# A change to a kernel

A Trainium2 kernel in raw Bass. Each change is traced through the code before it is run; then its result is given, and at the end why.

## The inputs

From the reference program:

~~~python
D_MODEL = 1024
BATCH = 1
SEQ = 512
DEPTH = 1
CHUNK = 64
Q_BLOCK = 128
POOL_WIDTH = D_MODEL // 2
POOL_WINDOWS = (2, 4, 8, 16)
N_POOL_GROUPS = len(POOL_WINDOWS)
POOL_GROUP = POOL_WIDTH // N_POOL_GROUPS
SB_HEAD_DIM = 64
SB_HEADS = (D_MODEL // 2) // SB_HEAD_DIM
SB_WIDTH = SB_HEADS * SB_HEAD_DIM
IN_WIDTH = POOL_WIDTH + 3 * SB_WIDTH
N_BRANCHES = 2
D_FF = 4 * D_MODEL
RMS_EPS = 1e-6
DEPTH_2 = 2
N_META = 16
N_A_LAYERS = DEPTH_2 // 2
N_B_LAYERS = DEPTH_2 - N_A_LAYERS
NORM_EPS = 1e-6
GDN_QK_HEADS = 8
GDN_V_HEADS = 16
GDN_DK = 128
GDN_DV = 128
GDN_CONV = 4
GDN_CHUNK = 64
GDN_QK_W = GDN_QK_HEADS * GDN_DK
GDN_V_W = GDN_V_HEADS * GDN_DV
GDN_CONV_W = 2 * GDN_QK_W + GDN_V_W
GDN_IN_W = GDN_CONV_W + GDN_V_W + 2 * GDN_V_HEADS
MLA_HEADS = 16
MLA_NOPE = 128
MLA_ROPE = 64
MLA_V = 128
MLA_Q_RANK = 256
MLA_KV_RANK = 128
MLA_QK = MLA_NOPE + MLA_ROPE
MLA_V_W = MLA_HEADS * MLA_V
MLA_IN_W = MLA_Q_RANK + MLA_V_W
ROPE_THETA = 10000.0
def setup_inputs(seed=0):
    out = dict(first_inputs(seed))
    for name, value in second_inputs(seed + 1).items():
        if name != "x":
            out[name + "_2"] = value
    return out
def setup_inputs(seed=0):
    import zlib
    import numpy as np
    out = dict(_drawn_inputs(seed))
    spreads = {}
    factors = {'pool_scale': 3.732,
     'b_gate': 8.0,
     'g_post_mix': 3.021,
     'g_pre_mlp': 3.278,
     'g_post_mlp': 3.426,
     'pre_norm_2': 2.696,
     'post_norm_2': 3.822,
     'gdn_out_norm_2': 5.064,
     'kv_norm_2': 5.725,
     'kv_latent_norm_2': 5.904,
     'mla_q_latent_norm_2': 8.0}
    for name, (base, spread) in spreads.items():
        noise = np.random.default_rng([zlib.crc32(name.encode()), seed]).standard_normal(out[name].shape)
        drawn = base * np.exp(spread * noise) if base else spread * noise
        out[name] = __import__('jax').numpy.asarray(drawn.astype(out[name].dtype))
    for name, factor in factors.items():
        out[name] = (out[name] * factor).astype(out[name].dtype)
    return out
~~~

## The kernel

This version passes the check below. Parts that the changes do not touch are left out, as marked.

~~~python
import concourse.bass as bass
import numpy as np
from concourse import mybir
from contextlib import ExitStack
F32 = mybir.dt.float32
FR = mybir.dt.float32r
BF16 = mybir.dt.bfloat16
ALU = mybir.AluOpType
ACT = mybir.ActivationFunctionType
AX = mybir.AxisListType
P = 128
D = 1024
KT = D // P
SEQ, META = 512, 16
T = META + SEQ
HALF = T // 2
PW = KT * P
RING = 4
AHEAD = 2
NG = 4
# ... lines 21 to 29 left out
P_BR = P_GATE + 8
P_OUT = P_BR + 8
P_FF = P_OUT + 8
P_GDN = P_FF + 64
P_KV = P_GDN + 64
# ... lines 35 to 41 stand in the diff
WIDTHS = (8, 4, 16, 8, 8, 8, 8, 8, 8, 8, 8, 1, 2, 1, 1, 16)
COL = {n: sum(WIDTHS[:i]) for i, n in enumerate(NAMES)}
NCOL = sum(WIDTHS)
(IDENT, TRI_U, NEG_TRI, NEG_ONES, ONES, MASK_SB, MASK_MLA, MEAN_D, MEAN_128, MEAN_256,
 NEG_TRIL_16, NEG_TRIU_16, META_LEVELS, LANE_LEVELS) = range(14)
# ... lines 47 to 76 left out
def build(nc, A, out):
    ctx = ExitStack()
    with ctx:
# ... lines 80 to 85 left out
        X = sb("x_res", KT * T)[:].rearrange("p (k t) -> p k t", k=KT)
# ... lines 87 to 121 left out
        F = sb("work", 9408)
        with nc.sbuf_tensor("y_split", [P, 2 * KT * T], FR) as yt:
            Y = yt[:].rearrange("p (h k t) -> p h k t", h=2, k=KT)
        OV = sb("ov", 2 * KT * T)
# ... lines 126 to 131 left out
        PS = ctx.enter_context(nc.psum_tensor("ps", [P, 8, 512], F32))
# ... lines 133 to 139 left out
        N2r = norm_scratch(OV, 0, SEQ)
# ... lines 141 to 172 left out
        accT = F[:, 0:KT * T].rearrange("p (k t) -> p k t", k=KT)
# ... lines 174 to 185 left out
        S = quad(OV, 7680)
# ... lines 187 to 211 left out
        qlat = tuple(v[:, 0:SEQ] for v in NK["tmp"])
        qsq = tuple(v[:, 0:SEQ] for v in NK["sq"])
        qrs = NK["sum"][:, 0:SEQ]
        ckv = AUX[:, 0:2 * T].rearrange("p (h t) -> p h t", h=2)
        cq = AUX[:, 2 * T:2 * T + 4 * SEQ].rearrange("p (h k t) -> p h k t", h=2, k=2)
# ... lines 217 to 222 left out
              OV[:, 912:1552].rearrange("p (c n) -> p c n", c=CHUNKS))
        rq = (OV[:, 528:1040], OV[:, 1040:1552])
        VT = OV[:, 1552:4112].rearrange("p (c n) -> p c n", c=CHUNKS)
        YM = yt[:, 4112:8208].rearrange("p (h k t) -> p h k t", h=2, k=4)
        mz = (qs_f[:, 0:SEQ], qs_f[:, SEQ:2 * SEQ], spare[:, 1280:1792], spare[:, 128:640])
# ... lines 228 to 233 stand in the diff
                sems[name] = ctx.enter_context(nc.semaphore(name))
            return sems[name]
        landed = [sem(f"landed{i}") for i in range(RING)]
        hi_ready = sem("hi_ready")
        lo_ready = sem("lo_ready")
        used = sem("panel_used")
        def mat(i, n=P):
            return mats[0:n, i, 0:n]
        def col(name, i=0, n=P):
            return cols[0:n, COL[name] + i:COL[name] + i + 1]
        def turn(p, i, length):
            return p if i is None else p + i * length
        def split_high(act, p, i=None, length=0):
            s = p % RING
            rounds = 16 * (p // RING + 1)
            act.wait_ge(landed[s], rounds if i is None else rounds + i * (16 * length // RING))
            if p >= RING:
                act.wait_ge(used, turn(p - RING + 1, i, length))
            act.activation(wsp[:, s, 0, :], raw[:, s, :], ACT.Copy).then_inc(hi_ready, 1)
        def split_low(pool, p, i=None, length=0):
            s = p % RING
            pool.wait_ge(hi_ready, turn(p + 1, i, length))
            pool.tensor_tensor(wsp[:, s, 1, :], raw[:, s, :], wsp[:, s, 0, :].bitcast(F32),
                               ALU.subtract).then_inc(lo_ready, 1)
        def mm3(pe, o, wh, wl, xh, xl, start, stop):
            pe.matmul(o, wh, xh, start=start, stop=False)
            pe.matmul(o, wh, xl, start=False, stop=False)
            return pe.matmul(o, wl, xh, start=False, stop=stop)
# ... lines 262 to 266 left out
        def panel(p, kt):
            s = p % RING
            c = slice(kt * P, (kt + 1) * P)
            return wsp[:, s, 0, c], wsp[:, s, 1, c]
        def tile_512(pe, p, b, x, i=None, length=0, x_ready=None, signal=True):
            pe.wait_ge(lo_ready, turn(p + 1, i, length))
# ... lines 273 to 277 left out
            last.then_inc(used, 1)
        def tile_T(pe, p, b, x, i=None, length=0, x_ready=None):
            pe.wait_ge(lo_ready, turn(p + 1, i, length))
# ... lines 281 to 284 left out
            last.then_inc(used, 1)
        NORMS = ["n1", "nA", "n2", "nB", "n3", "nC", "n4", "nD"]
        SPLITS = ["n1", "n2", "n3", "n4", "n5"]
        SCALED = ["n1", "n3"]
        ADDS = ["nA", "nB", "nC", "nD"]
        ON_PE = ["n2", "n3", "n4"]
        ON_DVE = ["n1", "nA", "nB", "nC", "nD"]
        def nth(tag, k, per=KT, among=NORMS):
            return per * among.index(tag) + k
        def split_ready(tag, k):
            return sem("norm_lo"), nth(tag, k, among=SPLITS)
        POOL_ADDS = (3, 5, 7)
        DVE_ADDS = (0, 1, 2, 4, 6)
        def added(tag, k):
            if k in POOL_ADDS:
                return sem("norm_added_pool"), nth(tag, POOL_ADDS.index(k) + 1, len(POOL_ADDS), among=ADDS)
            return sem("norm_added"), nth(tag, DVE_ADDS.index(k) + 1, len(DVE_ADDS), among=ADDS)
        def squares_read(tag, k):
            if tag in ON_PE:
                return sem("norm_acc"), nth(tag, k + 1, among=ON_PE)
            return sem("norm_sum"), nth(tag, max(1, k), KT - 2, among=ON_DVE)
        def norm_square(act, tag, src, N, kt, ready=None):
            if ready is not None:
                act.wait_ge(*ready(kt))
            if kt >= 2:
                act.wait_ge(*squares_read(tag, kt - 2))
            act.activation(N["sq"][kt % 2], src(kt), ACT.Square).then_inc(sem("norm_sq"), 1)
        def norm_squares(act, tag, src, N, ready=None):
            for kt in range(KT):
                norm_square(act, tag, src, N, kt, ready)
        def norm_sum_step(dve, tag, N, kt):
            dve.wait_ge(sem("norm_sq"), nth(tag, kt + 1))
            if kt > 1:
                dve.wait_ge(*squares_read(tag, kt - 1))
            dve.tensor_tensor(N["sum"], N["sq"][0] if kt == 1 else N["sum"], N["sq"][kt % 2],
                              ALU.add).then_inc(sem("norm_sum"), 1)
        def norm_sum(dve, tag, N):
            for kt in range(1, KT - 1):
                norm_sum_step(dve, tag, N, kt)
        def norm_mean(pe, tag, N, wide, b=4, m=MEAN_D):
            if tag in ON_PE:
                for kt in range(KT):
                    pe.wait_ge(sem("norm_sq"), nth(tag, kt + 1))
                    for a in range(2 if wide else 1):
                        w = HALF if wide else SEQ
                        last = pe.matmul(PS[:, b + a, 0:w], mat(m), N["sq"][kt % 2][:, a * w:(a + 1) * w],
                                         start=kt == 0, stop=kt == KT - 1)
                    last.then_inc(sem("norm_acc"), 1)
                return
            pe.wait_ge(*squares_read(tag, KT - 2))
            parts = ((b, slice(0, HALF)), (b + 1, slice(HALF, T))) if wide else ((b, slice(0, SEQ)),)
            for bank_, r in parts:
                pe.matmul(PS[:, bank_, 0:r.stop - r.start], mat(m), N["sum"][:, r], start=True, stop=False,
                          skip_group_check=True)
            pe.wait_ge(sem("norm_sq"), nth(tag, KT))
            for bank_, r in parts:
                last = pe.matmul(PS[:, bank_, 0:r.stop - r.start], mat(m), N["sq"][(KT - 1) % 2][:, r],
                                 start=False, stop=True, skip_group_check=True)
            last.then_inc(sem("norm_mean"), 1)
        def norm_rsqrt(act, tag, N, wide, b=4, to=None):
            if tag in ON_PE:
                act.wait_ge(*squares_read(tag, KT - 1))
            else:
                act.wait_ge(sem("norm_mean"), nth(tag, 1, 1, among=ON_DVE))
            src = acc2(b) if wide else PS[:, b, :]
            dst = two(N["rs"]) if wide else N["rs"]
            act.activation(dst, src, ACT.Ln, bias=col("eps")).then_inc(sem("norm_ln"), 1)
            act.wait_ge(sem("norm_ln"), nth(tag, 1, 1))
            act.activation(N["rs"] if to is None else to, N["rs"], ACT.Exp, scale=-0.5).then_inc(sem("norm_rs"), 1)
        def norm_apply(dve, tag, src, gain, N, lo_at, need=None):
            dve.wait_ge(sem("norm_rs"), nth(need or tag, 1, 1))
            for kt in range(KT + 1):
# ... lines 357 to 359 left out
                    dve.scalar_tensor_tensor(out=N["tmp"][kt % 2], in0=src(kt), scalar=col(gain, kt),
                                             in1=N["rs"], op0=ALU.mult, op1=ALU.mult)\
                       .then_inc(sem("norm_scaled"), 1)
                if kt:
                    dve.wait_ge(sem("norm_hi"), nth(tag, kt, among=SPLITS))
                    dve.tensor_tensor(lo_at(1, kt - 1), N["tmp"][(kt - 1) % 2],
                                      lo_at(0, kt - 1).bitcast(F32), ALU.subtract)\
                       .then_inc(sem("norm_lo"), 1)
        def norm_high(act, tag, N, at):
            for kt in range(KT):
                act.wait_ge(sem("norm_scaled"), nth(tag, kt + 1, among=SCALED))
                act.activation(at(0, kt), N["tmp"][kt % 2], ACT.Copy).then_inc(sem("norm_hi"), 1)
        def norm_add(dve, tag, src, gain, N, c, rs):
            dve.wait_ge(sem("norm_rs"), nth(tag, 1, 1))
            for kt in range(KT):
                if kt >= 2:
                    dve.wait_ge(*added(tag, kt - 2))
                dve.scalar_tensor_tensor(out=N["tmp"][kt % 2], in0=src(kt), scalar=col(gain, kt),
                                         in1=rs, op0=ALU.mult, op1=ALU.mult)\
                   .then_inc(sem("norm_branch"), 1)
                if kt in DVE_ADDS:
                    dve.wait_ge(sem("norm_branch"), nth(tag, kt + 1, among=ADDS))
                    dve.tensor_tensor(X[:, kt, c], X[:, kt, c], N["tmp"][kt % 2], ALU.add)\
                       .then_inc(sem("norm_added"), 1)
            dve.wait_ge(*added(tag, KT - 1))
        def gained_high(act, tag, kt, dst, src, gain, ready=None):
            if ready is not None:
                act.wait_ge(*ready)
            act.activation(dst, src, ACT.Copy, scale=col(gain, kt)).then_inc(sem("norm_hi"), 1)
        def gained_low(dve, tag, kt, dst, src, gain, hi):
            dve.wait_ge(sem("norm_hi"), nth(tag, kt + 1, among=SPLITS))
            dve.scalar_tensor_tensor(out=dst, in0=src, scalar=col(gain, kt), in1=hi.bitcast(F32),
                                     op0=ALU.mult, op1=ALU.subtract).then_inc(sem("norm_lo"), 1)
        def norm_add_odd(pool, tag, N, c):
            for kt in POOL_ADDS:
                pool.wait_ge(sem("norm_branch"), nth(tag, kt + 1, among=ADDS))
                pool.tensor_tensor(X[:, kt, c], X[:, kt, c], N["tmp"][1], ALU.add)\
                    .then_inc(sem("norm_added_pool"), 1)
        REAL, ALL = slice(META, T), slice(0, T)
# ... lines 399 to 423 left out
        def sigmoid(act, count, buf, out_ap):
            act.wait_ge(sem("sig_min"), count)
            act.activation(buf, buf, ACT.Ln, bias=1.0).then_inc(sem("sig_ln"), 1)
            act.wait_ge(sem("sig_ln"), count)
            act.activation(out_ap, buf, ACT.Exp, scale=-1.0).then_inc(sem("sigmoid"), 1)
        def carry_wait(pe, n):
            if n < P:
                pe.ldweights(mats_b[:, 0, :], tile_position=(0, 0))
        def joined(ap, l, odd):
            if len(ap.shape) == 2:
                return ap.rearrange("p (q two b) -> p q two b", two=2, b=2 ** l)[:, :, odd, :]
# ... lines 435 to 440 stand in the diff
            for q in range(4):
                sp.dma_start(X[:, 2 * q:2 * q + 2, META:T], A["x"][:, 2 * q:2 * q + 2, :]).then_inc(sem(f"x_in{q}"), 16)
            sp.dma_start(cols[:, :], A["cols"]).then_inc(sem("consts_in"), 16)
            sp.dma_start(mats[:, 0:NEG_TRIL_16, :], A["mats"][:, 0:NEG_TRIL_16, :]).then_inc(sem("consts_in"), 16)
            for p in range(RING):
                sp.dma_start(raw[:, p, :], A["w"][p]).then_inc(landed[p], 16)
            sp.dma_start(wp_raw, A["w_pool"]).then_inc(sem("small_in"), 16)
            sp.dma_start(wba_raw, A["w_ba"]).then_inc(sem("small_in"), 16)
            sp.dma_start(X[:, :, 0:META], A["meta"]).then_inc(sem("late_in"), 16)
            sp.dma_start(conv_w[:, :], A["conv"]).then_inc(sem("late_in"), 16)
            sp.dma_start(rows_ab[:, :], A["rows"]).then_inc(sem("late_in"), 16)
            sp.dma_start(mats[:, NEG_TRIL_16:NMAT, :], A["mats"][:, NEG_TRIL_16:NMAT, :])\
              .then_inc(sem("late_in"), 16)
            def refill(p, i=None, length=0):
                sp.wait_ge(lo_ready, turn(p + 1, i, length))
                src = A["w"][p + RING] if i is None else \
                    A["w"][bass.ds(i * length + (p + RING), 1)].rearrange("a p n -> p (a n)")
                sp.dma_start(raw[:, p % RING, :], src).then_inc(landed[p % RING], 16)
# ... lines 459 to 461 left out
            def gdn_group(g, first):
                def weights(j):
                    refill(turn(*gdn_panel(j, g)))
                def m_out(c):
                    sp.wait_ge(sem("g_m1"), gst(g, CHUNKS, ORDER.index(c) + 1))
                    if not first:
                        sp.wait_ge(sem("lanes_moved"), gst(g, ROWS_IN, 0))
# ... lines 469 to 477 left out
                if first:
                    sp.wait_ge(sem("ba_dve"), 7)
                    sp.dma_start(g_home.rearrange("a p t -> p a t"), decay_split.bitcast(F32))\
                      .then_inc(sem("rows_moved"), 16)
                    sp.wait_ge(sem("rows_moved"), 16)
# ... lines 483 to 490 left out
                sp.wait_ge(sem("lanes_moved"), gst(g, ROWS_IN, M_OUT))
                if not first:
                    sp.wait_ge(sem("g_t16"), gst(g, LATER, 0))
# ... lines 494 to 496 left out
                if g < NG - 1:
                    sp.wait_ge(sem("g_gr2"), gst(g, LATER, 0))
                    decays_in(g + 1)
                sp.wait_ge(sem("g_lane"), gst(g, LANE_OPS, LANE_OPS))
                sp.dma_start(w_home[0], lane_w).then_inc(sem("lanes_moved"), 16)
                sp.dma_start(w_home[1], lane_wt).then_inc(sem("lanes_moved"), 16)
                sp.wait_ge(sem("lanes_moved"), gst(g, ROWS_IN, W_OUT))
                for a, dst in enumerate((row_w, row_wt)):
                    sp.dma_start(dst.rearrange("p (a j) -> p a j", j=BLK),
# ... lines 506 to 508 left out
                    weights(j)
            gdn_groups(gdn_group)
            rest = STREAM - RING - (P_KV - RING)
            with sp.Fori(0, rest // RING) as i:
                for s in range(RING):
# ... lines 514 to 523 stand in the diff
                split_low(pool, p)
            with pool.Fori(0, (P_FF - P_PAIR) // RING) as i:
                for j in range(RING):
                    split_low(pool, P_PAIR + AHEAD + j, i, RING)
            norm_add_odd(pool, "nA", N1, REAL)
            pool.memset(F[:, 0:KT * SEQ], 0.0).then_inc(sem("acc_zero"), 1)
            with pool.Fori(0, (P_GDN - P_FF) // RING) as i:
                for j in range(RING):
                    split_low(pool, P_FF + AHEAD + j, i, RING)
            norm_add_odd(pool, "nB", N1, REAL)
            pool.memset(F[:, 0:KT * T], 0.0).then_inc(sem("acc_zero"), 1)
            def gdn_group(g, first):
                def low(j):
                    p, i, length = gdn_panel(j, g)
                    split_low(pool, p + AHEAD, i, length)
                w, wt = lane(lane_w), lane(lane_wt)
                def eliminate(k):
                    n = BLK - 1 - k
                    tmp = lane_tmp[:, 0:n * k].rearrange("p (i j) -> p i j", j=k)
# ... lines 543 to 548 left out
                    pool.tensor_tensor(below, below, tmp, ALU.subtract).then_inc(sem("g_lane"), 1)
# ... lines 550 to 580 left out
                if not first:
                    pool.wait_ge(sem("z_lo"), gst(g, 4, 0))
# ... lines 583 to 589 left out
                pool.tensor_tensor(TN[0][0:META, :, 0:META],
                                   mats[0:META, IDENT:IDENT + 1, 0:META].to_broadcast([META, HG, META]),
                                   C0[0][0:META, :, 0:META], ALU.subtract).then_inc(sem("g_t0"), 1)
# ... lines 593 to 601 left out
            for t in range(5):
                split_low(pool, P_KV - 4 + AHEAD + t)
            norm_add_odd(pool, "nC", NK, ALL)
            pool.memset(F[:, 0:KT * T], 0.0).then_inc(sem("acc_zero"), 1)
            for p in range(P_KV + AHEAD + 1, P_MLA + AHEAD):
                split_low(pool, p)
            def mla_group(g, first):
                for j in range(MLA_FIRST if first else 12):
# ... lines 610 to 618 stand in the diff
            norm_squares(act, "n1", lambda k: X[:, k, REAL], N1, ready=lambda k: (sem(f"x_in{k // 2}"), 16))
            act.wait_ge(sem("consts_in"), 32)
            act.activation(ones_r[:, 0, :], mats[:, NEG_TRI, :], ACT.Copy).then_inc(sem("const_act"), 1)
            act.activation(ones_r[:, 1, :], mats[:, NEG_ONES, :], ACT.Copy).then_inc(sem("const_act"), 1)
# ... lines 623 to 625 left out
            for p in range(AHEAD):
                split_high(act, p)
            norm_rsqrt(act, "n1", N1, False)
            norm_high(act, "n1", N1, hs(REAL))
# ... lines 630 to 636 left out
            def pool_front(g):
                act.wait_ge(used, P_U + g + 1)
# ... lines 639 to 646 left out
            def pool_back(g):
                act.wait_ge(sem("pool_scaled"), g + 1)
                act.activation(Y[:, 0, g, REAL], pool_r[g % 2], ACT.Copy).then_inc(sem("pool_y"), 1)
# ... lines 650 to 654 left out
            def pair(i, first=False):
                front = P_PAIR + 5 * i
                for j, dst in enumerate((qf, kf, vf)):
                    if j == 2 or not first and j:
                        split_high(act, front + AHEAD + j)
                    act.wait_ge(used, front + j + 1)
# ... lines 661 to 663 left out
                for j in range(2):
# ... lines 665 to 668 left out
                    for k in range(5):
                        if k < 4:
# ... lines 671 to 674 left out
                            act.activation(ab, PS[:, 7 - k, P * (3 - k):SEQ], ACT.Abs).then_inc(sem("att_abs"), 1)
                        if k:
                            c8, _, ab = step(k - 1)
                            act.wait_ge(sem("att_e"), c8)
                            act.activation(ab, ab, ACT.Ln, bias=1.0).then_inc(sem("att_ln"), 1)
                        if k < 4:
                            c8, _, ab = step(k)
                            act.wait_ge(sem("att_abs"), c8)
                            act.activation(ab, ab, ACT.Exp, scale=-1.0).then_inc(sem("att_e"), 1)
# ... lines 684 to 693 left out
                    if j == 0:
                        act.wait_ge(used, front + 4)
# ... lines 696 to 698 left out
                act.wait_ge(used, front + 5)
# ... lines 700 to 703 left out
                for j, b in enumerate((2, 3)):
                    r = slice(64 * j, 64 * j + 64)
                    act.activation(Y[r, 0, 4 + i, REAL], PS[r, b, :], ACT.Copy).then_inc(sem("o_hi"), 1)
# ... lines 707 to 712 left out
            for j in range(8):
# ... lines 714 to 716 left out
                act.wait_ge(used, P_GATE + j + 1)
# ... lines 718 to 797 left out
            def gdn_group(g, first):
# ... lines 799 to 820 left out
                    act.activation(two(l2r[t % 2]), acc2(6), ACT.Ln, bias=col("eps")).then_inc(sem("l2_ln"), 1)
                    act.wait_ge(sem("l2_ln"), c)
                    act.activation(l2r[t % 2], l2r[t % 2], ACT.Exp, scale=-0.5).then_inc(sem("l2_rs"), 1)
                def decays(c):
# ... lines 825 to 829 left out
                    for h in range(HG):
                        act.activation(e[:, h, :], PS[0:n, DECAY_BANK[c], h * P:h * P + n], ACT.Abs,
                                       scale=1.0 if c else -1.0,
                                       bias=smg[0:n, 2, c, h:h + 1]).then_inc(sem("g_eabs"), 1)
# ... lines 834 to 930 left out
                    act.activation(RO[:, :, 0:n], bank(2, n), ACT.Ln, bias=col("eps")).then_inc(sem("g_oln"), 1)
# ... lines 932 to 986 left out
            act.dma_start(X[:, 2:KT, :], x_home[:, 2:KT, :]).then_inc(sem("x_in1"), 16)
# ... lines 988 to 990 left out
            act.wait_ge(sem("g_gr2"), LATER * NG)
# ... lines 992 to 1001 left out
            act.activation(NK["sq"][0], rt[1], ACT.Square).then_inc(sem("lat_act"), 1)
            split_high(act, P_KV + 5)
            act.wait_ge(sem("lat_pe"), 1)
            act.activation(two(rt[0]), acc2(0), ACT.Ln, bias=col("eps")).then_inc(sem("lat_act"), 1)
            act.wait_ge(sem("lat_act"), 2)
            act.activation(rt[0], rt[0], ACT.Exp, scale=-0.5).then_inc(sem("lat_act"), 1)
            act.wait_ge(sem("lat_dve"), 6)
            act.activation(qsq[0], qlat[0], ACT.Square).then_inc(sem("lat_act"), 1)
            act.wait_ge(sem("lat_dve"), 7)
            act.activation(ckv[:, 0, :], rt[1], ACT.Copy).then_inc(sem("lat_act"), 1)
            act.activation(gate_rs, NK["rs"][:, META:T], ACT.Copy).then_inc(sem("lat_act"), 1)
            split_high(act, P_KV + 6)
            act.wait_ge(sem("lat_dve"), 9)
            act.activation(qsq[1], qlat[1], ACT.Square).then_inc(sem("lat_act"), 1)
            act.wait_ge(sem("lat_pe"), 2)
            act.activation(qrs, PS[:, 3, :], ACT.Ln, bias=col("eps")).then_inc(sem("lat_act"), 1)
            act.wait_ge(sem("lat_act"), 8)
            act.activation(qrs, qrs, ACT.Exp, scale=-0.5).then_inc(sem("lat_act"), 1)
# ... lines 1020 to 1023 left out
            def mla_group(g, first):
# ... lines 1025 to 1029 left out
                def exp_z(t):
# ... lines 1031 to 1033 left out
                    act.activation(mzsig, mz[t], ACT.Exp, scale=-1.0).then_inc(sem("sig_exp"), 1)
# ... lines 1035 to 1040 left out
                if not first:
                    for t in range(4):
                        act.activation(YM[:, 0, t, :], mz[t], ACT.Copy).then_inc(sem("z_hi"), 1)
                split_ahead(2)
                p, i, length = mla_panel(2, g)
                act.wait_ge(used, turn(p + 1, i, length))
# ... lines 1047 to 1051 left out
                for u in range(18):
# ... lines 1053 to 1064 left out
                    if 1 <= u <= 16 and u % 2 == 0:
# ... lines 1066 to 1069 left out
                        act.activation(PT[1][0:META, 0, :], PS[0:META, 3, 0:P], ACT.Copy)\
# ... lines 1071 to 1079 left out
                    if u in (3, 5, 7, 9):
                        sigmoid(act, nth_mz(g, (u - 3) // 2), mzsig, mzsig)
                    if u >= 2 and u % 2 == 0:
                        split_ahead(4 + u // 2)
            mla_loop(act, mla_group)
# ... lines 1085 to 1094 stand in the diff
                return ap.unsqueeze(2).to_broadcast([n, HG, w])
            def mat_h(i, n):
                return mats[0:n, i, 0:n].unsqueeze(1).to_broadcast([n, HG, n])
            def pairs(ap, n, w):
                return ap.unsqueeze(2).to_broadcast([n, 2, 2, w])
# ... lines 1100 to 1105 left out
            norm_sum(dve, "n1", N1)
# ... lines 1107 to 1189 left out
            for m in range(8):
                b = m % 2
                dve.wait_ge(used, P_BR + m + 1)
# ... lines 1193 to 1209 left out
            dve.wait_ge(sem("norm_rs"), nth("nA", 1, 1))
# ... lines 1211 to 1213 left out
                dve.scalar_tensor_tensor(out=N1["tmp"][k % 2], in0=mixf[:, k, :], scalar=col("g_post_mix", k),
                                         in1=N1["rs"], op0=ALU.mult, op1=ALU.mult)\
                   .then_inc(sem("norm_branch"), 1)
                if k in DVE_ADDS:
                    dve.wait_ge(sem("norm_branch"), nth("nA", k + 1, among=ADDS))
                    dve.tensor_tensor(X[:, k, REAL], X[:, k, REAL], N1["tmp"][k % 2], ALU.add)\
                       .then_inc(sem("norm_added"), 1)
# ... lines 1221 to 1225 left out
            dve.wait_ge(sem("norm_rs"), nth("n2", 1, 1))
# ... lines 1227 to 1233 left out
                    dve.scalar_tensor_tensor(out=relu[b], in0=PS[:, m % 4, :], scalar=0.0, in1=N1["rs"],
                                             op0=ALU.max, op1=ALU.mult).then_inc(sem("ff_relu"), 1)
# ... lines 1236 to 1483 left out
                       .then_inc(sem("z_lo"), 1)
# ... lines 1485 to 1490 left out
                        dve.wait_ge(sem("out_half"), gst(g, 4, m // 2 + 1 - 4))
# ... lines 1492 to 1563 left out
                    dve.wait_ge(sem("out_half"), 4 * (NG - 1) + m // 2 + 1)
# ... lines 1565 to 1573 left out
            dve.wait_ge(sem("norm_rs"), nth("nC", 1, 1))
# ... lines 1575 to 1577 left out
                dve.scalar_tensor_tensor(out=NK["tmp"][k % 2], in0=accT[:, k, :], scalar=col("post_norm_0", k),
                                         in1=NK["rs"], op0=ALU.mult, op1=ALU.mult)\
                   .then_inc(sem("norm_branch"), 1)
                if k in DVE_ADDS:
                    dve.wait_ge(sem("x_in1" if k > 1 else "x_in0"), 32)
                    dve.wait_ge(sem("norm_branch"), nth("nC", k + 1, among=ADDS))
                    dve.tensor_tensor(X[:, k, :], X[:, k, :], NK["tmp"][k % 2], ALU.add).then_inc(sem("norm_added"), 1)
# ... lines 1585 to 1589 left out
            dve.memset(tiny[:, 8:9], 0.0).then_inc(sem("m_add"), 8)
# ... lines 1591 to 1593 left out
            dve.wait_ge(sem("norm_rs"), nth("n4", 1, 1))
            dve.tensor_tensor(two(rt[1]), acc2(0), two(NK["rs"]), ALU.mult).then_inc(sem("lat_dve"), 1)
# ... lines 1596 to 1603 left out
            dve.tensor_tensor(krope, rk[0], NK["rs"], ALU.mult).then_inc(sem("lat_dve"), 1)
            def scaled_latent(t):
                dve.wait_ge(used, P_KV + 3 + t + 1)
                dve.tensor_tensor(qlat[t], PS[:, 6 + t, :], NK["rs"][:, META:T], ALU.mult).then_inc(sem("lat_dve"), 1)
# ... lines 1608 to 1623 left out
            def low_y(t, count):
                dve.wait_ge(sem("z_hi"), count)
                dve.tensor_tensor(YM[:, 1, t, :], mz[t], YM[:, 0, t, :].bitcast(F32), ALU.subtract)\
                   .then_inc(sem("z_lo"), 1)
            def mla_group(g, first):
                def panel_used(j):
                    p, i, length = mla_panel(j, g)
                    dve.wait_ge(used, turn(p + 1, i, length))
# ... lines 1632 to 1658 left out
                def gate_y(t):
                    dve.wait_ge(sem("z_silu"), gst(g, 4, 16 + t + 1))
                    dve.wait_ge(sem("m_oev"), gst(g, 16, UNITS.index((t, 3 if t % 2 == 0 else 1)) + 1))
                    dve.tensor_tensor(mz[t], QN[:, t, :], mz[t], ALU.mult).then_inc(sem("z_y"), 1)
                def add_out(m):
                    if m % 2:
                        panel_used(7 + m // 2)
                    else:
                        dve.wait_ge(sem("out_half"), gst(g, 4, 4 * NG + m // 2 + 1 - 4))
                    dve.wait_ge(sem("m_add"), gst(g, 8, m + 1 - 8))
                    dve.tensor_tensor(accT[:, m, REAL], accT[:, m, REAL], PS[:, FILL[m % 2], :], ALU.add)\
                       .then_inc(sem("m_add"), 1)
# ... lines 1671 to 1706 left out
                    if u in (10, 11):
                        gate_y(11 - u)
                gate_y(3)
                gate_y(2)
# ... lines 1711 to 1727 stand in the diff
                return PS[0:n, b, h * P:h * P + w]
            def pool_map(g):
                pe.wait_ge(sem("wp_lo"), 2)
                pe.wait_ge(sem("pool_lo"), g + 1)
                if g:
                    pe.wait_ge(sem("pool_scaled"), g)
                c = slice(g * P, (g + 1) * P)
                mm3(pe, PS[:, 3, :], wp_s[:, 0, c], wp_s[:, 1, c], pool_c[g % 2][0], pool_c[g % 2][1], True, True)\
                    .then_inc(sem("pool_mm"), 1)
            pe.wait_ge(sem("consts_in"), 32)
            norm_mean(pe, "n1", N1, False)
            pe.wait_ge(lo_ready, P_U + 2)
            for kt in range(KT):
                pe.wait_ge(*split_ready("n1", kt + 1))
                for m in range(2):
                    last = mm3(pe, PS[:, m, :], *panel(P_U + m, kt), HS[:, 0, kt, REAL], HS[:, 1, kt, REAL],
                               kt == 0, kt == KT - 1)
                    if kt == KT - 1:
                        last.then_inc(used, 1)
# ... lines 1747 to 1750 left out
            def gate_part(p, b, k0, k1):
                if k0 == 0:
                    pe.wait_ge(lo_ready, p + 1)
# ... lines 1754 to 1756 left out
                if k1 == KT:
                    last.then_inc(used, 1)
            def pair(i, first=False):
# ... lines 1760 to 1772 left out
                def scores(j):
                    r = slice(64 * j, 64 * j + 64)
                    for k in range(4):
# ... lines 1776 to 1780 left out
                        pe.matmul(PS[:, 4 + st, P * st:P * st + P], mats_b[:, 0, :], mats_b[:, 1, :],
                                  start=False, stop=True, skip_group_check=True).then_inc(sem("z_ready"), 1)
# ... lines 1783 to 1857 left out
                        pe.wait_ge(sem("norm_sq"), nth("n2", kt + 1))
# ... lines 1859 to 1907 left out
            def gdn_group(g, first):
                def ready(j):
# ... lines 1910 to 2187 left out
                            pe.wait_ge(sem("z_lo"), gst(g, 4, kt + 1 - 4))
                        last = mm3t(pe, 6, *part(12 + m // 2, 4 * (m % 2) + kt), YX, kt, kt == 0, kt == 3)
                    if k1 == 4:
                        last.then_inc(used if m % 2 else sem("out_half"), 1)
                for c in range(CHUNKS):
# ... lines 2193 to 2230 left out
                    if c:
                        pe.wait_ge(sem("g_qd"), later)
                        pe.wait_ge(sem("g_store"), at - 1)
                        for h in range(HG):
                            pe.matmul(quads(4, h, P, n), S[:, h, :], QD[:, h, 0:n], start=h == 0, stop=False,
                                      skip_group_check=True)
# ... lines 2237 to 2264 left out
                            pe.wait_ge(sem("z_lo"), 4 * NG - 4 + kt + 1)
                        last = mm3t(pe, 2 * half, *panel(P_KV - 4 + t, 4 * half + kt), YX, kt, kt == 0, kt == 3)
                    last.then_inc(used if half else sem("out_half"), 1)
            norm_mean(pe, "nC", NK, True)
            pe.wait_ge(lo_ready, P_KV + 3)
            pe.wait_ge(sem("norm_rs"), nth("nC", 1, 1))
# ... lines 2271 to 2276 left out
                pe.wait_ge(sem("norm_sq"), nth("n4", kt + 1))
# ... lines 2278 to 2281 left out
            pe.wait_ge(sem("norm_ln"), nth("n4", 1, 1))
# ... lines 2283 to 2295 left out
            def mla_group(g, first):
# ... lines 2297 to 2317 left out
                        pe.wait_ge(sem("m_add"), gst(g, 8, m - 1))
                    for kt in range(4):
                        if m == 0:
                            pe.wait_ge(sem("z_lo"), gst(g, 4, 16 - 4 + kt + 1))
                        last = mm3(pe, PS[:, FILL[m % 2], :], *part(7 + m // 2, 4 * (m % 2) + kt),
                                   YM[:, 0, kt, :], YM[:, 1, kt, :], kt == 0, kt == 3)
                    last.then_inc(used if m % 2 else sem("out_half"), 1)
# ... lines 2325 to 2330 left out
                if not first:
                    pe.wait_ge(sem("z_copy"), gst(g, 4, 16))
                    pe.wait_ge(sem("m_add"), gst(g, 8, 0))
# ... lines 2334 to 2349 left out
                last.then_inc(used, 1)
                if first:
                    pe.wait_ge(sem("lat_dve"), 13)
                for q in range(2):
# ... lines 2354 to 2364 left out
                    last.then_inc(used, 1)
# ... lines 2366 to 2386 left out
                def mask_scores(u):
                    bank_, lo_, hi_ = key_parts(u)[-1]
                    pe.matmul(PS[:, bank_, hi_ - lo_ - P:hi_ - lo_], mats_b[:, 0, :], mats_b[:, 2, :],
                              start=False, stop=True, skip_group_check=True).then_inc(sem("m_s"), 1)
                for u in range(18):
# ... lines 2392 to 2397 left out
                    if 1 <= u <= 16:
# ... lines 2399 to 2404 left out
                        for c in range(i + 2):
# ... lines 2406 to 2410 left out
                            last = pe.transpose(dst, PR[b][:, o:o + n], mat(IDENT))
# ... lines 2412 to 2421 left out
                                             PT[b][0:n, c, :], start=c == 0, stop=c == i + 1)
                        last.then_inc(sem("m_o"), 1)
                j = (MLA_FIRST if first else 12) - 1
                panel_split(j)
# ... lines 2426 to 2446 stand in the diff
        return np.ascontiguousarray(x.T.reshape(-1, P, x.shape[0]).transpose(1, 0, 2))
    def tiles(w):
        k, m = w.shape
        return w.reshape(k // P, P, m // P, P).transpose(2, 1, 0, 3)
    def whole(w):
        return tiles(w).reshape(-1, P, PW)
    def packed(w):
# ... lines 2454 to 2456 left out
        return t.reshape(-1, P, PW)
# ... lines 2458 to 2460 left out
    out.append(win[0:4])
# ... lines 2462 to 2480 left out
    out.append(whole(win[:, 0:256]))
# ... lines 2482 to 2486 left out
    for g in range(NG):
        h = slice(4 * g, 4 * g + 4)
        out.append(packed(np.concatenate([up[:, h, 0].reshape(128, 512), up[:, h, 1].reshape(128, 512)], axis=1)))
        r = qup[:, h, 128:192]
        swapped = np.concatenate([r[:, :, 32:64], r[:, :, 0:32]], axis=2)
        out.append(packed(np.concatenate([r.reshape(256, 256), swapped.reshape(256, 256)], axis=1)))
        out.append(packed(qup[:, h, 0:128].reshape(256, 512)))
        out.append(whole(win[:, 256 + 512 * g:256 + 512 * (g + 1)]))
        if g:
# ... lines 2496 to 2502 stand in the diff
        return v.reshape(-1, P).T
    inv = (1.0 / np.arange(1, 17)).astype(np.float32)
    vec = [column(f["g_pre_mix"]), column(f["pool_scale"]), column(f["b_gate"]), column(f["g_post_mix"]),
           column(f["g_pre_mlp"]), column(f["g_post_mlp"]), column(f["pre_norm_2"][0]),
           column(f["post_norm_2"][0]), column(f["pre_norm_2"][1]), column(f["post_norm_2"][1]),
           column(f["kv_norm_2"]), column(f["kv_latent_norm_2"]), column(f["mla_q_latent_norm_2"][0]),
           column(f["gdn_out_norm_2"][0]), np.full((P, 1), 1e-6, np.float32), np.tile(inv, (P, 1))]
    conv = f["gdn_conv_w_2"][0].T.reshape(32, P, 4)
    order = [t for g in range(NG) for t in (8 + 2 * g, 9 + 2 * g, 2 * g, 2 * g + 1,
                                            16 + 4 * g, 17 + 4 * g, 18 + 4 * g, 19 + 4 * g)]
    conv = conv[order].transpose(1, 0, 2).reshape(P, NG * 32)
    rows = np.tile(np.concatenate([f["gdn_a_log_2"][0], f["gdn_dt_bias_2"][0]]), (P, 1))
    a, b = np.arange(P)[:, None], np.arange(P)[None, :]
    one = np.ones((P, P))
    mats = [a == b, a <= b, -1.0 * (a >= b), -one, one, np.where(a >= b, -1e30, 0.0),
# ... lines 2518 to 2546 left out
~~~

## The check

Each version is built for the chip and then run in the instruction-level simulator with its race detector on. The run must end, and the outputs must be finite and agree with the reference within bounds. A version can fail by a data race, a semaphore race, a deadlock, NaN or inf, wrong values, a read of memory that it has not written, or a refusal by the build. The simulator fills memory that was never written with NaN and refuses most reads of bytes that still belong to an earlier tile. The race detector takes semaphore waits and drains, with what follows from them, as order. Queue order serves between TensorE's matmuls and transposes, except in the row-tile case below; on another engine it does not order a compute instruction's write after an earlier compute instruction's read, whatever the distance. It also counts as data races, when nothing orders them, two engines on one PSUM bank and 32-partition quadrant, reads included; two matmuls from different row tiles of one tiling mode into one bank and quadrant; and two Pool instructions in which different Q7 cores both read or both write the same 16 partitions, the cores being counted from each operand's start partition. A wait on an engine's compute instruction covers its earlier compute instructions. Most reads of SBUF or PSUM bytes last written under another tensor's name are refused, padding included.

## Change 1, to the kernel above

~~~diff
--- before.py
+++ after.py
@@ -35,7 +35,7 @@
 P_MLA = P_KV + 5
 MLA_FIRST = 8
 PANELS = P_MLA + 48
-STREAM = PANELS + AHEAD
+STREAM = PANELS
 NAMES = ("g_pre_mix", "pool_scale", "b_gate", "g_post_mix", "g_pre_mlp", "g_post_mlp",
          "pre_norm_0", "post_norm_0", "pre_norm_1", "post_norm_1", "kv_norm",
          "kv_latent_norm", "q_latent_norm", "out_norm", "eps", "inverse")
@@ -228,6 +228,9 @@
         mzsig = wba_f[:, 0:SEQ]
         FILL = (5, 1)
         TAIL = (4, 6, 5, 1)
+        def tail_bank(h, m):
+            o = 256 * (m // 4)
+            return PS[:, TAIL[m % 4], o:o + 256]
         sems = {}
         def sem(name):
             if name not in sems:
@@ -435,6 +438,28 @@
             return ap.rearrange("p h (q two b) -> p h q two b", two=2, b=2 ** l)[:, :, :, odd, :]
         def gst(i, n, k):
             return i * n + k
+        TAIL_HALVES = (slice(0, SEQ // 2), slice(SEQ // 2, SEQ))
+        def real(r):
+            return slice(META + r.start, META + r.stop)
+        def tail_out(h, m):
+            return sem("out_half"), 4 * NG + 4 * (NG - 1) + KT * h + m + 1
+        def tail_added(h, m):
+            return sem("m_add"), 8 * NG + KT * h + m + 1
+        def tail_sq(h, k):
+            return sem("norm_sq"), nth("nD", KT * h + k + 1)
+        def tail_sum(h, k):
+            return sem("norm_sum"), nth("nD", (KT - 2) * h + max(1, k), KT - 2, among=ON_DVE)
+        def tail_mean(h):
+            return sem("norm_mean"), nth("nD", h + 1, 1, among=ON_DVE)
+        def tail_root(name, h):
+            return sem(name), nth("nD", h + 1, 1)
+        def tail_branch(h, k):
+            return sem("norm_branch"), nth("nD", KT * h + k + 1, among=ADDS)
+        def tail_done(h, k):
+            if k in POOL_ADDS:
+                return sem("norm_added_pool"), nth("nD", len(POOL_ADDS) * h + POOL_ADDS.index(k) + 1,
+                                                   len(POOL_ADDS), among=ADDS)
+            return sem("norm_added"), nth("nD", len(DVE_ADDS) * h + DVE_ADDS.index(k) + 1, len(DVE_ADDS), among=ADDS)
         block = ctx.enter_context(nc.Block())
         @block.sync
         def _(sp):
@@ -514,10 +539,11 @@
                     refill(P_KV - RING + s, i, RING)
             for p in range(P_KV - RING + rest // RING * RING, STREAM - RING):
                 refill(p)
-            for k in range(KT):
-                sp.wait_ge(*added("nD", k))
-                sp.dma_start(out[:, k, :], X[:, k, META:T]).then_inc(sem("stored"), 16)
-            sp.wait_ge(sem("stored"), 16 * KT)
+            for h, r in enumerate(TAIL_HALVES):
+                for k in range(KT):
+                    sp.wait_ge(*tail_done(h, k))
+                    sp.dma_start(out[:, k, r], X[:, k, real(r)]).then_inc(sem("stored"), 16)
+            sp.wait_ge(sem("stored"), 2 * 16 * KT)
         @block.gpsimd
         def _(pool):
             for p in range(P_PAIR + AHEAD):
@@ -610,9 +636,13 @@
                     p, i, length = mla_panel(j, g)
                     split_low(pool, p + AHEAD, i, length)
             mla_loop(pool, mla_group)
-            for t in range(4):
-                split_low(pool, PANELS - 4 + AHEAD + t)
-            norm_add_odd(pool, "nD", N2r, REAL)
+            for p in range(PANELS - 4 + AHEAD, PANELS):
+                split_low(pool, p)
+            for h, r in enumerate(TAIL_HALVES):
+                for k in POOL_ADDS:
+                    pool.wait_ge(*tail_branch(h, k))
+                    pool.tensor_tensor(X[:, k, real(r)], X[:, k, real(r)], N2r["tmp"][1][:, r], ALU.add)\
+                        .then_inc(sem("norm_added_pool"), 1)
         @block.scalar
         def _(act):
             act.preload_act_table_set("natural_log_exp_and_others")
@@ -1085,10 +1115,27 @@
             act.wait_ge(sem("z_y"), 32)
             for t in range(4):
                 act.activation(YM[:, 0, t, :], mz[t], ACT.Copy).then_inc(sem("z_hi"), 1)
-            for t in range(4):
-                split_high(act, PANELS - 4 + AHEAD + t)
-            norm_squares(act, "nD", lambda k: accT[:, k, REAL], N2r, ready=lambda k: (sem("m_add"), 8 * NG + k + 1))
-            norm_rsqrt(act, "nD", N2r, False, to=PS[:, 7, :])
+            for p in range(PANELS - 4 + AHEAD, PANELS):
+                split_high(act, p)
+            def tail_square(h, k):
+                r = TAIL_HALVES[h]
+                act.wait_ge(*tail_added(h, k))
+                if k >= 2:
+                    act.wait_ge(*tail_sum(h, k - 2))
+                act.activation(N2r["sq"][k % 2][:, r], accT[:, k, real(r)], ACT.Square).then_inc(sem("norm_sq"), 1)
+            def tail_rsqrt(h):
+                r = TAIL_HALVES[h]
+                act.wait_ge(*tail_mean(h))
+                act.activation(N2r["rs"][:, r], PS[:, 0, r], ACT.Ln, bias=col("eps")).then_inc(sem("norm_ln"), 1)
+                act.wait_ge(*tail_root("norm_ln", h))
+                act.activation(PS[:, 7, r], N2r["rs"][:, r], ACT.Exp, scale=-0.5).then_inc(sem("norm_rs"), 1)
+            for k in range(KT):
+                tail_square(0, k)
+            for k in range(KT):
+                tail_square(1, k)
+                if k == 1:
+                    tail_rsqrt(0)
+            tail_rsqrt(1)
         @block.vector
         def _(dve):
             def heads(ap, n, w):
@@ -1711,17 +1758,47 @@
             mla_loop(dve, mla_group)
             for t in range(4):
                 low_y(t, 28 + t + 1)
-            for m in range(8):
-                if m % 2:
-                    dve.wait_ge(used, PANELS - 4 + m // 2 + 1)
-                else:
-                    dve.wait_ge(sem("out_half"), 4 * NG + 4 * (NG - 1) + m // 2 + 1)
-                dve.wait_ge(sem("m_add"), 24 + m + 1)
-                dve.tensor_tensor(accT[:, m, REAL], accT[:, m, REAL], PS[:, TAIL[m % 4], :], ALU.add)\
-                   .then_inc(sem("m_add"), 1)
+            def tail_add(h, m):
+                c = real(TAIL_HALVES[h])
+                dve.wait_ge(*tail_out(h, m))
+                if h == 0:
+                    dve.wait_ge(sem("m_add"), 24 + m + 1)
+                dve.tensor_tensor(accT[:, m, c], accT[:, m, c], tail_bank(h, m), ALU.add).then_inc(sem("m_add"), 1)
+            def tail_sum_step(h, k):
+                r = TAIL_HALVES[h]
+                total = N2r["sum"][:, r]
+                dve.wait_ge(*tail_sq(h, k))
+                if k > 1:
+                    dve.wait_ge(*tail_sum(h, k - 1))
+                dve.tensor_tensor(total, N2r["sq"][0][:, r] if k == 1 else total, N2r["sq"][k % 2][:, r],
+                                  ALU.add).then_inc(sem("norm_sum"), 1)
+            def tail_norm(h, k):
+                r = TAIL_HALVES[h]
+                c, tmp = real(r), N2r["tmp"][k % 2][:, r]
+                dve.wait_ge(*tail_root("norm_rs", h))
+                if k >= 2:
+                    dve.wait_ge(*tail_done(h, k - 2))
+                dve.scalar_tensor_tensor(out=tmp, in0=accT[:, k, c], scalar=col("post_norm_1", k),
+                                         in1=PS[:, 7, r], op0=ALU.mult, op1=ALU.mult)\
+                   .then_inc(sem("norm_branch"), 1)
+                if k in DVE_ADDS:
+                    dve.wait_ge(*tail_branch(h, k))
+                    dve.tensor_tensor(X[:, k, c], X[:, k, c], tmp, ALU.add).then_inc(sem("norm_added"), 1)
+            for m in range(KT):
+                tail_add(0, m)
                 if m >= 2:
-                    norm_sum_step(dve, "nD", N2r, m - 1)
-            norm_add(dve, "nD", lambda k: accT[:, k, REAL], "post_norm_1", N2r, REAL, PS[:, 7, :])
+                    tail_sum_step(0, m - 1)
+            for m in range(KT):
+                tail_add(1, m)
+                if m >= 2:
+                    tail_sum_step(1, m - 1)
+                if 3 <= m < KT - 1:
+                    tail_norm(0, m - 3)
+            for k in range(KT - 4, KT):
+                tail_norm(0, k)
+            for k in range(KT):
+                tail_norm(1, k)
+            dve.wait_ge(*tail_done(1, KT - 1))
         @block.tensor
         def _(pe):
             def quads(b, h, n, w):
@@ -2426,21 +2503,35 @@
                 pe.matmul(PS[:, 7, 0:2], part(j, 0)[0], cq[:, 0, 0, 0:2],
                           start=True, stop=True).then_inc(used, 1)
             mla_loop(pe, mla_group)
-            for t in range(4):
-                pe.wait_ge(lo_ready, PANELS - 4 + t + 1)
-                for half in range(2):
-                    m = 2 * t + half
-                    if m >= 4:
-                        pe.wait_ge(sem("m_add"), 32 + m - 3)
-                    elif m >= 2:
+            def tail_tile(h, m):
+                r = TAIL_HALVES[h]
+                if h:
+                    pe.wait_ge(*tail_added(0, m))
+                else:
+                    if m % 2 == 0:
+                        pe.wait_ge(lo_ready, PANELS - 4 + m // 2 + 1)
+                    if m in (2, 3):
                         pe.wait_ge(sem("m_add"), 24 + m + 5)
-                    for kt in range(4):
-                        if m == 0:
-                            pe.wait_ge(sem("z_lo"), 28 + kt + 1)
-                        last = mm3(pe, PS[:, TAIL[m % 4], :], *panel(PANELS - 4 + t, 4 * half + kt),
-                                   YM[:, 0, kt, :], YM[:, 1, kt, :], kt == 0, kt == 3)
-                    last.then_inc(used if half else sem("out_half"), 1)
-            norm_mean(pe, "nD", N2r, False)
+                for kt in range(4):
+                    if h == 0 and m == 0:
+                        pe.wait_ge(sem("z_lo"), 28 + kt + 1)
+                    last = mm3(pe, tail_bank(h, m), *panel(PANELS - 4 + m // 2, 4 * (m % 2) + kt),
+                               YM[:, 0, kt, r], YM[:, 1, kt, r], kt == 0, kt == 3)
+                last.then_inc(sem("out_half"), 1)
+            def tail_average(h):
+                r = TAIL_HALVES[h]
+                pe.wait_ge(*tail_sum(h, KT - 2))
+                pe.matmul(PS[:, 0, r], mat(MEAN_D), N2r["sum"][:, r], start=True, stop=False, skip_group_check=True)
+                pe.wait_ge(*tail_sq(h, KT - 1))
+                pe.matmul(PS[:, 0, r], mat(MEAN_D), N2r["sq"][(KT - 1) % 2][:, r], start=False, stop=True,
+                          skip_group_check=True).then_inc(sem("norm_mean"), 1)
+            for m in range(KT):
+                tail_tile(0, m)
+            for m in range(KT):
+                tail_tile(1, m)
+                if m == 1:
+                    tail_average(0)
+            tail_average(1)
 def host_layout(inp):
     f = {k: np.asarray(v) for k, v in inp.items()}
     def feature_major(x):
@@ -2496,7 +2587,6 @@
             out.append(mla_out(g - 1))
         out.append(np.zeros((1, P, PW), np.float32))
     out.append(mla_out(NG - 1))
-    out.append(np.zeros((AHEAD, P, PW), np.float32))
     w = np.concatenate(out, axis=0)
     assert w.shape[0] == STREAM
     def column(v):
~~~

### Trace

1. Hunks in diff order.
- `STREAM = PANELS`: panel count; two padding panels go.
- `tail_bank(h, m)`: banks 4, 6, 5, 1, columns `256 * (m // 4)` onward.
- `TAIL_HALVES` and the `tail_*` helpers: targets for `out_half`, `m_add`, the `norm_*` semaphores.
- sync: 16 stores of half rows, final wait 256.
- gpsimd: two splits instead of four; six half-width adds into `X`.
- scalar: two splits; 16 half squares, two `tail_rsqrt` (reads bank 0, writes bank 7).
- vector: 16 half adds into `accT`, 12 sum steps, 16 `tail_norm`.
- tensor: 16 half tiles, two averages in bank 0; `used` increments become `out_half`.
- host: the zero padding is dropped.

2. Stream. P_MLA = P_KV + 5 and PANELS = P_MLA + 48, so `rest` = PANELS - P_KV = 53. The loop makes 13 trips, and the remainder runs p = P_KV + 48, one refill, which reads panel p + 4 = P_KV + 52 = PANELS - 1. The DRAM array ends there, since `w.shape[0] == STREAM`. Are the last panels split? Group 3 with j = 11 is panel PANELS - 5, so its split is PANELS - 3. The new ranges add PANELS - 2 and PANELS - 1. `split_high` of PANELS - 1 waits for `used` at PANELS - 4, reached by the panels before the tail. No printed wait needs `used` higher, so its missing tail increments strand nobody. The h = 1 tiles read the last four panels again; four ring slots hold them and nothing refills them.

3. Counts. `out_half` before the tail is 16 + 12 = 28; `tail_out(0,0)` is 29, and h = 1, m = 7 is 28 + 16 = 44, matching 16 increments. `m_add` starts the tail at 32 (memset 8, three groups of 8); `tail_added(0,0)` is 33 and `tail_added(1,7)` is 48. For "nD", `norm_sq` targets are 57 to 72; `norm_sum` has base 24 and ends at 36; `norm_mean` 5 and 6; `norm_ln` and `norm_rs` 8 and 9. `norm_added` has base 15 and ends at 25, `norm_added_pool` has base 9 and ends at 15. Each tail increment of these comes from one engine in the order of the targets. Stores: 16 DMAs times 16 is 256, as waited for.

4. Deadlock? PE runs (0,0..7), (1,0), (1,1), then `tail_average(0)`. That needs sum 6 of half 0, which DVE makes at m = 7 of its first loop, and `tail_sq(0, 7)`, which ACT makes after `tail_added(0, 7)`. ACT then does squares (1,0), (1,1) and `tail_rsqrt(0)`. DVE at h = 1, m = 2 needs from ACT nothing after square (1,1), which precedes that root. At m = 3 `tail_norm(0,0)` waits for the root, whose PE input is already ahead. Pool's add (0,3) follows DVE's branch (0,3), at m = 6. No cycle appears.

5. PSUM banks in half 0, by hand. The first five tile writes are:
- m = 0: bank 4, columns 0:256
- m = 1: bank 6, columns 0:256
- m = 2: bank 5, columns 0:256
- m = 3: bank 1, columns 0:256
- m = 4: bank 4, columns 256:512

Waits in `tail_tile(0, m)` are `lo_ready` at even m, `m_add` at `24 + m + 5` for m = 2 and 3 only (31 and 32, the last group's adds out of `FILL` banks 5 and 1), and `z_lo` at m = 0. DVE reads bank 4 in `tail_add(0, 0)`: it waits for `out_half` 29, reads `tail_bank(0, 0)`, and raises `m_add` to 33.

6. Is the m = 4 write ordered after that read? Its one wait is `lo_ready` for panel PANELS - 2, value PANELS - 1. The producer chain is Pool's `split_low`, then ACT's `split_high(PANELS - 2)`, which waits on `landed` and on `used` at PANELS - 5. ACT's earlier `z_y` wait and `z_hi` copies precede DVE's `low_y` work, and `low_y` itself precedes `tail_add(0, 0)` on DVE. PE's `z_lo` wait covers DVE's work only up to those `low_y` instructions. The `m_add` 32 wait at m = 3 names the last group's add, not 33. Thus no chain reaches the tail add. The old code had `pe.wait_ge(sem("m_add"), 32 + m - 3)`, which is 33 at m = 4; the change removed it.

7. Do distinct columns rescue it? The two accesses share bank 4 and all four quadrants. The Trainium skill's PSUM page states that the collision rule goes by bank and 32-partition quadrant and that disjoint columns of a bank still collide. PE may begin (0,4) after its tiles 1 to 3 while DVE has not finished reading (0,0). The missing order exists whatever the timing; m = 5, 6 and 7 repeat it on banks 6, 5 and 1. This is a data race of the PSUM-bank kind.

8. Half 1. `tail_tile(1, 0)` writes bank 4, columns 0:256, after `tail_added(0, 0)`, value 33. The DVE read of (0,4), columns 256:512 of bank 4, ends only at `m_add` 37, which PE does not wait for there. The wait protects the bytes but not the bank. At m = 4, `tail_added(0, 4)` gives 37, while the DVE add (1,0), a read of bank 4, raises 41. The same hole again.

9. Bank 0. PE's half-1 average comes after `tail_sum(1, 6)`. DVE makes that sum after `tail_norm(0,0)`, which waited for ACT's root of half 0, so ACT's `Ln` read of bank 0 is finished. This bank closes within the tail.

10. Bank 7. ACT's Exp in `tail_rsqrt(1)` writes `PS[:, 7, r]` for columns 256:512. Its chain is mean (1), then sum (1,6), done by DVE at m = 7. DVE issues `tail_norm(0, 4)` to `tail_norm(0, 7)` after that sum, and each reads bank 7, columns 0:256. ACT waits for none of them, so a second bank conflict, ACT write against DVE read, stands later in time.

11. SBUF. Squares use `sq[k % 2][:, r]` with disjoint halves; square k waits for sum k - 2, and sum k has then read its buffer. `tail_norm(h, k)` waits for `tail_done(h, k - 2)` before rewriting `tmp`; the halves are disjoint, so h = 1, k = 0 touches new columns. Each store waits for its own half's `tail_done`. These close. The arithmetic and the data layout would give right values, as each tile is a whole start-to-stop group over its own columns.

12. Weighing. Counts, stream length and progress hold. The bank-4 conflict between PE tile (0,4) and the DVE add (0,0) is met first and is unordered on every schedule; step 8's and the bank-7 conflict follow. The forecast is a data race on a PSUM bank.

Verdict before the run: it fails with a data race (chance of passing: 3 in 100).

### Result

The version failed with a data race.

~~~text
PsumBankConflict: PSUM bank conflict (core 0): PE WRITE(ps) and the earlier DVE READ(ps) both use PSUM bank 4, partitions 0-31, and nothing orders them: the earlier instruction is DVE instruction #1639 and engine PE is only synchronized with DVE instructions through #1638.
Prior Instruction I-7333 : DVE TensorTensor wait:S[m_add]>=25 out=[dt.float32@work_set+16:[[9408, 128], [1, 256]]] in=[dt.float32@work_set+16:[[9408, 128], [1, 256]], dt.float32@ps_set+2048:[[4096, 128], [1, 256]]] op=AluOpType.add  update:S[m_add]++1
Current Instruction I-17661 :  PE Matmult wait:S[lo_ready]>=228 out=[dt.float32@ps_set+2304:[[4096, 128], [1, 256]]] in=[dt.float32r@y_split_set+4112:[[8448, 128], [1, 256]], dt.float32r@wsp_set+6144:[[8192, 128], [1, 128]]] start_tensor_calc=True stop_tensor_calc=False tile_size=(128, 128) tile_position=(0, 0) 
~~~

## Trying a fix

Step 6 found this: the PE write at `ps_set+2304` with `lo_ready>=228` is tile (0,4), bank 4; the DVE read at `ps_set+2048`, #1639, is `tail_add(0, 0)`. Steps 8 and 10 name the same slip in half 1 and on bank 7; all three need waits.

~~~diff
--- before.py
+++ after.py
@@ -1129,4 +1129,6 @@
                 act.activation(N2r["rs"][:, r], PS[:, 0, r], ACT.Ln, bias=col("eps")).then_inc(sem("norm_ln"), 1)
                 act.wait_ge(*tail_root("norm_ln", h))
+                if h:
+                    act.wait_ge(*tail_branch(0, KT - 1))
                 act.activation(PS[:, 7, r], N2r["rs"][:, r], ACT.Exp, scale=-0.5).then_inc(sem("norm_rs"), 1)
             for k in range(KT):
@@ -2506,11 +2508,8 @@
             def tail_tile(h, m):
                 r = TAIL_HALVES[h]
-                if h:
-                    pe.wait_ge(*tail_added(0, m))
-                else:
-                    if m % 2 == 0:
-                        pe.wait_ge(lo_ready, PANELS - 4 + m // 2 + 1)
-                    if m in (2, 3):
-                        pe.wait_ge(sem("m_add"), 24 + m + 5)
+                if h == 0 and m % 2 == 0:
+                    pe.wait_ge(lo_ready, PANELS - 4 + m // 2 + 1)
+                if h or m >= 2:
+                    pe.wait_ge(sem("m_add"), 8 * NG + KT * h + m - 3)
                 for kt in range(4):
                     if h == 0 and m == 0:
~~~

Tile (0,4) now waits for `m_add` 33, (1,0) for 37 and (1,4) for 41, each the add four tiles back on its bank; tiles 2 and 3 keep 31 and 32. ACT's second Exp waits for `norm_branch` 32, the last half-0 read of bank 7. Every awaited DVE instruction needs only earlier PE and ACT work, so no cycle appears. The remaining risk is a clash in left-out lines; it weighs little. Chance of passing: 86 in 100.

The patched version passed the check.

The run confirms that the patched version passes; it was not run on a chip. The patch cures the fault by real order: every later tile follows the add four tiles back. It gives up part of the overlap: half-1 tiles follow later adds, and the second Exp waits for half 0's last read of bank 7. That hunk was not tested alone. The forecast's "needs only earlier PE and ACT work" is false: `norm_branch` 32 also needs Pool's add (0,5), through `tail_done(0, 5)`.

## Why change 1 failed

The deciding rule, in the check and on the Trainium skill's PSUM page, goes by bank and 32-partition quadrant, so disjoint columns do not help. Before the change, `pe.wait_ge(sem("m_add"), 32 + m - 3)` put each tile from m = 4 on after the last add out of its bank.

On a chip the harm would come if the accesses overlapped: that page reports a collision error and wrong reads for a TensorE write against a VectorE read, disjoint columns included.

The trace in hindsight. The forecast was right. Steps 5 to 7 decided it: they name the reported pair and the removed wait.

Step 11 is false in "sum k has then read its buffer": square k overwrites what sum k - 2 read (sum 1 for k = 2), and sum k comes after square k. The closure stands.

The result confirms step 6's missing chain. The faults of steps 8 and 10 were never reported by a run, as the check stopped earlier. The code supports both, and the patched version has neither: `8 * NG + KT * h + m - 3` covers each bank's previous add in both halves, and `tail_branch(0, KT - 1)` puts the second root after half 0's bank 7 reads.

To carry over. When a change packs two PSUM tiles into different columns of one bank, check that any two accesses to that bank and quadrant by different engines, reads included, are ordered by semaphore waits or by what follows from them, whatever their columns. This holds for a TensorE write against a VectorE read, as on bank 4, and for a ScalarE write against a VectorE read, as on bank 7.
